# A change to a kernel

A Trainium2 kernel in raw Bass. Each change is traced through the code before it is run; then its result is given, and at the end why.

## The inputs

From the reference program:

~~~python
D_MODEL = 1024
BATCH = 1
SEQ = 256
DEPTH = 4
N_MIXERS = 3
FOX_HEADS = 16
FOX_HEAD_DIM = D_MODEL // FOX_HEADS
Q_BLOCK = 128
S5_GROUP = 16
S5_GROUPS = D_MODEL // S5_GROUP
S5_STATE = 64
SCAN_CHUNK = 128
POOL_WINDOWS = (2, 4, 8, 16)
POOL_GROUP = D_MODEL // len(POOL_WINDOWS)
D_FF = ((8 * D_MODEL + 3 * 256 - 1) // (3 * 256)) * 256
DN_ALPHA = (2.0 * DEPTH) ** 0.25
DN_BETA = (8.0 * DEPTH) ** -0.25
LN_EPS = 1e-5
N_FOX = (DEPTH + 2) // 3
N_S5 = (DEPTH + 1) // 3
N_POOL = DEPTH // 3
kernel_name = "fox_s5_pool_interleaved_deepnorm"
_drawn_inputs = setup_inputs
def setup_inputs(seed: int = 0) -> dict:
    key = jax.random.key(seed)
    ks = jax.random.split(key, 32)
    f32 = jnp.float32
    def nrm(k, shape, sc):
        return jax.random.normal(k, shape, f32) * sc
    d = D_MODEL
    a_im_base = math.pi * jnp.arange(S5_STATE, dtype=f32)
    return {
        "x": nrm(ks[0], (BATCH, SEQ, d), 1.0),
        "ln_g": 1.0 + nrm(ks[1], (DEPTH, 2, d), 0.02),
        "ln_b": nrm(ks[2], (DEPTH, 2, d), 0.02),
        "fox_w_qkv": nrm(ks[3], (N_FOX, d, 3 * d), d ** -0.5),
        "fox_w_f": nrm(ks[4], (N_FOX, d, FOX_HEADS), 0.1 * d ** -0.5),
        "fox_b_f": jax.random.uniform(ks[5], (N_FOX, FOX_HEADS), f32, 1.0, 6.0),
        "fox_w_o": nrm(ks[6], (N_FOX, d, d), DN_BETA * d ** -0.5),
        "s5_w_in": nrm(ks[7], (N_S5, d, d), d ** -0.5),
        "s5_a_re": -0.5 + nrm(ks[8], (N_S5, S5_GROUPS, S5_STATE), 0.01),
        "s5_a_im": a_im_base + nrm(ks[9], (N_S5, S5_GROUPS, S5_STATE), 0.01),
        "s5_log_dt": jax.random.uniform(ks[10], (N_S5, S5_GROUPS), f32, math.log(1e-3), math.log(1e-1)),
        "s5_b_re": nrm(ks[11], (N_S5, S5_GROUPS, S5_STATE, S5_GROUP), (2 * S5_GROUP) ** -0.5),
        "s5_b_im": nrm(ks[12], (N_S5, S5_GROUPS, S5_STATE, S5_GROUP), (2 * S5_GROUP) ** -0.5),
        "s5_c_re": nrm(ks[13], (N_S5, S5_GROUPS, S5_GROUP, S5_STATE), S5_STATE ** -0.5),
        "s5_c_im": nrm(ks[14], (N_S5, S5_GROUPS, S5_GROUP, S5_STATE), S5_STATE ** -0.5),
        "s5_d": nrm(ks[15], (N_S5, d), 1.0),
        "s5_w_glu": nrm(ks[16], (N_S5, d, 2 * d), DN_BETA * d ** -0.5),
        "s5_b_glu": nrm(ks[17], (N_S5, 2 * d), 0.02),
        "pool_w_in": nrm(ks[18], (N_POOL, d, d), d ** -0.5),
        "pool_w_grp": nrm(ks[19], (N_POOL, len(POOL_WINDOWS), POOL_GROUP, POOL_GROUP), POOL_GROUP ** -0.5),
        "pool_scale": 1.0 + nrm(ks[20], (N_POOL, d), 0.02),
        "pool_w_out": nrm(ks[21], (N_POOL, d, d), DN_BETA * d ** -0.5),
        "ffn_w1": nrm(ks[22], (DEPTH, d, D_FF), d ** -0.5),
        "ffn_w3": nrm(ks[23], (DEPTH, d, D_FF), d ** -0.5),
        "ffn_w2": nrm(ks[24], (DEPTH, D_FF, d), DN_BETA * D_FF ** -0.5),
    }
def setup_inputs(seed=0):
    import zlib
    import numpy as np
    out = dict(_drawn_inputs(seed))
    spreads = {}
    factors = {'fox_w_f': 37.087,
     's5_a_re': 64.0,
     's5_a_im': 64.0,
     's5_log_dt': 64.0,
     's5_b_re': 64.0,
     's5_b_im': 64.0,
     's5_c_re': 64.0,
     's5_c_im': 64.0,
     's5_b_glu': 28.294,
     'pool_scale': 76.324}
    for name, (base, spread) in spreads.items():
        noise = np.random.default_rng([zlib.crc32(name.encode()), seed]).standard_normal(out[name].shape)
        drawn = base * np.exp(spread * noise) if base else spread * noise
        out[name] = __import__('jax').numpy.asarray(drawn.astype(out[name].dtype))
    for name, factor in factors.items():
        out[name] = (out[name] * factor).astype(out[name].dtype)
    return out
~~~

## The kernel

This version passes the check below. Parts that the changes do not touch are left out, as marked.

~~~python
from contextlib import ExitStack
import numpy as np
import concourse.bass as bass
from concourse import mybir
F32 = mybir.dt.float32
F32R = mybir.dt.float32r
I32 = mybir.dt.int32
ALU = mybir.AluOpType
ACT = mybir.ActivationFunctionType
AX_X = mybir.AxisListType.X
P = 128
SEQ = 256
D = 1024
KC = D // P
TM = SEQ // P
HALF = 512
DEPTH = 4
D_FF = 2816
FCH = D_FF // P
HEADS, HD = 16, 64
# ... lines 21 to 25 left out
ALPHA = (2.0 * DEPTH) ** 0.25
LN_EPS = 1e-5
NEG = -1.0e30
RAW = 4
SPL = 4
# ... lines 31 to 36 stand in the diff
T_FFN = 3 * FCH
MIXERS = ("fox", "s5", "pool", "fox")
MIX_TILES = {"fox": T_FOX, "s5": T_S5, "pool": T_POOL}
# ... lines 40 to 47 left out
C_N = C_ID16 + GC
WIN_EDGE = SEQ
WIN_N = WIN_EDGE + P
# ... lines 51 to 55 left out
def constants():
# ... lines 57 to 67 left out
    for w, win in enumerate(WINDOWS):
        at = C_N + w * WIN_N
# ... lines 70 to 76 left out
def build(nc, t, layers=DEPTH, last_ffn=True):
    starts = []
    at = 0
    for l in range(layers):
        starts.append(at)
        at += MIX_TILES[MIXERS[l]] + T_FFN
    n_tiles = at
    n_ln = 2 * layers
    F0, S0 = starts[0] + T_FOX, starts[1]
# ... lines 86 to 91 stand in the diff
        place, before, held = [], [], {}
        for c in range(n_tiles):
            if c == QA_OUT:
                order = order[:2] + more[2:] + order[2:]
            if c == CT_LEFT:
                order = [p for p in order if p in first]
            if c == G0:
                order = first
            if c == CT_IN:
# ... lines 101 to 106 stand in the diff
            place.append(p)
            before.append(held.get(p))
            held[p] = c
        for c in (QA_OUT + 2, QA_OUT + 3, CT_IN, CT_IN + 1, CT_IN + 2, CT_IN + 3):
            before[c] = None
        return place, before
    place, before = ring()
    with ExitStack() as ctx:
        def sb(name, shape, dt=F32):
            return ctx.enter_context(nc.sbuf_tensor(name, shape, dt))
        def sem(name):
            return ctx.enter_context(nc.semaphore(name))
        def overlay(*specs):
            with ExitStack() as inner:
                return [inner.enter_context(nc.sbuf_tensor(n, s, d)) for n, s, d in specs]
        bank = [ctx.enter_context(nc.psum_tensor(f"bank{i}", [P, HALF], F32)) for i in range(8)]
# ... lines 123 to 137 left out
        raw = sb("raw", [P, RAW, D])
        whi = sb("whi", [P, SPL, D], F32R)
        wlo = sb("wlo", [P, SPL, D], F32R)
        x_tm = sb("x_tm", [P, TM, D])
# ... lines 142 to 149 left out
        silu = sb("silu", [P, SEQ])
        hval = sb("hval", [P, SEQ])
        with ExitStack() as inner:
            hhi = inner.enter_context(nc.sbuf_tensor("hhi", [P, 2, SEQ], F32R))
            hlo = inner.enter_context(nc.sbuf_tensor("hlo", [P, 2, SEQ], F32R))
        zg, = overlay(("zg", [HEADS, 4, SEQ], F32))
        sc_last, = overlay(("sc_last", [P, 2, 3 * P], F32))
        turn_sb = sb("turn_sb", [P, 2, HALF])
        _, h3hi, h3lo, h4hi, h4lo = overlay(("below_h3", [P, D], F32), ("h3hi", [P, SEQ], F32R), ("h3lo", [P, SEQ], F32R),
                                            ("h4hi", [P, SEQ], F32R), ("h4lo", [P, SEQ], F32R))
# ... lines 160 to 165 stand in the diff
                return h3hi[:, :], h3lo[:, :]
            if c == FCH - 1:
                return h4hi[:, :], h4lo[:, :]
            return hhi[:, c % 2, :], hlo[:, c % 2, :]
        ohi, olo = overlay(("ohi", [P, KC, SEQ], F32R), ("olo", [P, KC, SEQ], F32R))
        cosT, sinT = overlay(("cosT", [P, GROUPS, NBLK], F32), ("sinT", [P, GROUPS, NBLK], F32))
        sb("held", [P, 2 * KC * SEQ])
        ka, vt, sc, pT, ones, wf_hi, wf_lo = overlay(
            ("ka", [KQ, HEADS, SEQ], F32), ("vt", [P, TM, D], F32),
            ("sc", [P, 2, 3 * P], F32), ("pT", [P, 2, 3 * P], F32), ("ones", [HEADS, SEQ], F32),
            ("wf_hi", [P, KC, HEADS], F32R), ("wf_lo", [P, KC, HEADS], F32R))
        BT = sb("BT", [P, GROUPS, P])
        _, qa_first = overlay(("below_qa_first", [P, EXT * D], F32), ("qa_first", [KQ, HEADS, SEQ], F32))
# ... lines 179 to 185 left out
        def ahead_at(l, step):
            return AHEAD if l > 0 else min(step // 3, 2) if step < PAIRS else min(2 + step - PAIRS, AHEAD)
        ext_hi, ext_lo = ext[:, :, 0, :], ext[:, :, 1, :]
# ... lines 189 to 204 stand in the diff
            return toepA[:, g, :] if g < GROUPS // 2 else BT[:, g - GROUPS // 4, :]
        def after_fox(n):
            return n >= 0 and n % 2 == 0 and MIXERS[n // 2] == "fox"
# ... lines 208 to 224 left out
        raw_landed = [sem(f"raw_landed{i}") for i in range(RAW)]
        w_hi, w_lo, w_used = sem("w_hi"), sem("w_lo"), sem("w_used")
        small_landed, cst_landed, prm_landed, id_landed = sem("small_landed"), sem("cst_landed"), sem("prm_landed"), sem("id_landed")
        qa0_rows = sem("qa0_rows")
        wfhi_sb, wflo_sb, gate_c, mag_ready = sem("wfhi_sb"), sem("wflo_sb"), sem("gate_c"), sem("mag_ready")
        later_landed, x_landed, bglu_landed = sem("later_landed"), [sem("x0_landed"), sem("x1_landed")], sem("bglu_landed")
        ones_set, bhi_sb, blo_sb = sem("ones_set"), sem("bhi_sb"), sem("blo_sb")
        acc_read = sem("acc_read")
        sub_done, zeros_set = sem("sub_done"), sem("zeros_set")
        var_ready, std_ready = sem("var_ready"), sem("std_ready")
        xn_ready = [sem("xn0_ready"), sem("xn1_ready")]
        up_ps, hT_ps = sem("up_ps"), sem("hT_ps")
        xnT_ready, xhi_ready, xT_ready = sem("xnT_ready"), sem("xhi_ready"), sem("xT_ready")
        gb_landed = sem("gb_landed")
# ... lines 239 to 244 stand in the diff
        v_sb, q_sb, k_sb = sem("v_sb"), sem("q_sb"), sem("k_sb")
        s_ps, s_sb, e_sb, p_sb = sem("s_ps"), sem("s_sb"), sem("e_sb"), sem("p_sb")
        pT_ps, pT_sb, o_ps, ohi_sb, olo_sb = sem("pT_ps"), sem("pT_sb"), sem("o_ps"), sem("ohi_sb"), sem("olo_sb")
        prm_act, prm_dve = sem("prm_act"), sem("prm_dve")
        lam_ready, zz_ready, bc_scaled, b0_copied, turns = sem("lam_ready"), sem("zz_ready"), sem("bc_scaled"), sem("b0_copied"), sem("turns")
        wb_ps, bt_sb, bt_made, m_ps, m_sb, m_d, m_st, zero_st, tables = (
            sem(n) for n in ("wb_ps", "bt_sb", "bt_made", "m_ps", "m_sb", "m_d", "m_st", "zero_st", "tables"))
        u_ps, ug0_sb, ug1_sb = sem("u_ps"), sem("ug0_sb"), sem("ug1_sb")
        tp_ld = [sem(f"tp_ld{j}") for j in range(4)]
        u0_sb, u1_sb, uT_ps, uT_sb = sem("u0_sb"), sem("u1_sb"), sem("uT_ps"), sem("uT_sb")
        u2_ld = [sem("u2_ld0"), sem("u2_ld1")]
        by_n_ps, by_n_sb, by_n_sw = sem("by_n_ps"), sem("by_n_sb"), sem("by_n_sw")
        st_ps, st_sb, sw_ps, rot_sb, g_sb, gw_ps, hs_sb = (sem(n) for n in ("st_ps", "st_sb", "sw_ps", "rot_sb", "g_sb", "gw_ps", "hs_sb"))
        y_ps, y_sb, yT_ps, yhi_sb, ylo_sb = (sem(n) for n in ("y_ps", "y_sb", "yT_ps", "yhi_sb", "ylo_sb"))
        glu_ps, sig_sb = sem("glu_ps"), sem("sig_sb")
        win_landed, uh_ps, uh_sb = sem("win_landed"), sem("uh_ps"), sem("uh_sb")
        pool_ps, phi_sb, plo_sb = sem("pool_ps"), sem("phi_sb"), sem("plo_sb")
        pg_ps, zhi_sb, zlo_sb = sem("pg_ps"), sem("zhi_sb"), sem("zlo_sb")
# ... lines 263 to 301 left out
        def _(sp):
            sp.dma_start(cst[:, 0:P], t["consts"][:, 0:P]).then_inc(id_landed, 16)
            sp.dma_start(x_tm[:, 0, :], t["x"][0:P, :]).then_inc(x_landed[0], 16)
            for c in range(RAW):
# ... lines 306 to 308 left out
                if c == 1:
                    sp.dma_start(cst[:, P:], t["consts"][:, P:C_N]).then_inc(cst_landed, 16)
                    for dst, src in FIRST:
                        sp.dma_start(dst, src).then_inc(small_landed, 16)
            def toep_load(j):
                dst = toepA[:, 16 * j:16 * j + 16, :] if j < 2 else BT[:, 16 * (j - 1):16 * (j - 1) + 16, :]
                sp.dma_start(dst, t["toep"][:, j * 2 * D:(j + 1) * 2 * D].rearrange("p (g n) -> p g n", g=16)).then_inc(tp_ld[j], 16)
            def u_moves(h):
                sp.wait_ge(u1_sb, h + 1)
                for j in (2 * h, 2 * h + 1):
                    sp.dma_start(U2[32 * j + 16:32 * j + 32, :, :], u_tm[:, 1, 256 * j:256 * j + 256]).then_inc(u2_ld[h], 16)
            def toep_moves(T0):
                sp.wait_ge(m_st, 16 * 64)
                sp.wait_ge(w_used, T0 + KC)
                toep_load(0)
                toep_load(1)
                for j in (2, 3):
                    sp.wait_ge(by_n_ps, j)
                    toep_load(j)
                sp.wait_ge(by_n_ps, 4)
                for r in range(4):
# ... lines 330 to 340 stand in the diff
                    if MIXERS[l] == "pool" and at in range(MIX_TILES["pool"]):
# ... lines 342 to 351 stand in the diff
                    h, k = (c - T1) // 4, T1 + 2 * ((c - T1) % 4)
                    sp.dma_start(raw[:, c % RAW, :].rearrange("p (k d) -> p k d", k=2),
                                 t["w"][k:k + 2, :, h * HALF:(h + 1) * HALF].rearrange("k p d -> p k d")).then_inc(raw_landed[c % RAW], 16)
                else:
                    sp.dma_start(raw[:, c % RAW, :], t["w"][tile_at(c)]).then_inc(raw_landed[c % RAW], 16)
                if c == T1 + 4 + RAW:
                    u_moves(0)
                if c == T1 + KC + RAW - 1:
                    u_moves(1)
                    toep_moves(T1)
            sp.wait_ge(out_ready[1], 1)
            sp.dma_start(t["out"][P:SEQ, 0:HALF], x_tm[:, 1, 0:HALF]).then_inc(stored, 16)
        @block.gpsimd
        def _(pool):
            pool.wait_ge(cst_landed, 16)
            own = [0]
            def step(ins):
                own[0] += 1
                ins.then_inc(pool_own, 1)
                pool.wait_ge(pool_own, own[0])
            TT = nc.gpsimd.tensor_tensor
# ... lines 373 to 380 left out
            def s5_parameters():
# ... lines 382 to 414 left out
                step(TT(mag8[:, :], r(4), r(4), ALU.mult))
                nc.gpsimd.memset(r(31)[:, 0:1], 0.0).then_inc(lam_ready, 1)
            def s5_turns():
                pool.wait_ge(w_used, CT_LEFT)
# ... lines 419 to 421 left out
                step(TS(prm[:, 1, :], prm[:, 1, :], sgn, None, ALU.mult))
                nc.gpsimd.memset(cosT[:, :, 0:1], 1.0)
# ... lines 424 to 430 stand in the diff
                        bc = lambda v: v[:, gs].unsqueeze(2).to_broadcast([P, n_g, k])
                        e1, e2 = (slot[0][:, i * HALF:i * HALF + n_g * k].rearrange("p (g n) -> p g n", g=n_g) for i in range(2))
                        cmul(cosT[:, gs, k:2 * k], sinT[:, gs, k:2 * k], cosT[:, gs, 0:k], sinT[:, gs, 0:k], bc(a[0]), bc(a[1]), e1, e2)
                    if 2 * k < NBLK:
# ... lines 435 to 440 stand in the diff
                if kind == "fox":
                    if l > 0:
# ... lines 443 to 446 left out
                    if l == 0 and layers > 1:
                        s5_parameters()
                        step(nc.gpsimd.memset(slot[2][:, 0:D], 0.0))
                        for k in range(8):
                            pool.dma_start(t["toep"][:, k * D:(k + 1) * D], slot[2][:, 0:D]).then_inc(zero_st, 16)
                        pool.wait_ge(zero_st, 16 * 8)
                for k in range(2):
# ... lines 454 to 457 left out
                    if kind == "s5" and k == 1 and "pool" in MIXERS[:layers]:
# ... lines 459 to 461 left out
                    if n == 1 and layers > 1:
                        s5_turns()
                        for h in range(2):
                            pool.wait_ge(m_d, h + 1)
# ... lines 466 to 471 stand in the diff
            nxt = [0]
            own = [0]
            def step(ins):
                own[0] += 1
                ins.then_inc(act_own, 1)
                act.wait_ge(act_own, own[0])
            def hi(c):
                act.wait_ge(raw_landed[c % RAW], 16 * (c // RAW + 1))
                if before[c] is not None:
                    act.wait_ge(w_used, before[c] + 1)
                if c in (QA_OUT + 2, QA_OUT + 3):
                    act.wait_ge(s_ps, HEADS)
                if c == FAR:
# ... lines 485 to 491 stand in the diff
                    nxt[0] += 1
            def high(n, m, b):
                act.wait_ge(xnT_ready, nth(n, m, b))
                nc.scalar.activation(xhi[:, 2 * b:2 * b + 2, m * P:(m + 1) * P],
                                     xn_at(n, m, b).rearrange("p (k t) -> p k t", k=2), ACT.Copy).then_inc(xhi_ready, 1)
# ... lines 497 to 504 left out
            def m_half(h):
                for i in range(2):
                    act.wait_ge(m_ps, 2 * h + i + 1)
                    nc.scalar.copy(Msb[h][:, 4 * i:4 * i + 4, :], m_bank(h, i)[:, :].rearrange("p (g n) -> p g n", g=4)).then_inc(m_sb, 1)
# ... lines 509 to 530 left out
            def ffn(l, n):
                T0 = starts[l] + MIX_TILES[MIXERS[l]]
                E0 = FCH * l
                L = AHEAD if l > 0 else 0
                top = T0 + T_FFN + (AHEAD - 1 if l > 0 else 1)
                def split_to(c):
                    hi_to(min(c, top))
                def silu_half(m):
                    nc.scalar.activation(silu[:, :].rearrange("p (c f) -> p c f", c=2),
                                         up_half(n, m)[:, :].rearrange("p (c a f) -> p c a f", c=2, a=2)[:, :, 0, :], ACT.Silu).then_inc(silu_ready, 1)
# ... lines 541 to 563 stand in the diff
                act.wait_ge(h_ready, E0 + 1)
                silu_half(1)
                h_half(0)
                split_to(T0 + 6)
                h_half(1)
                if s5_here:
                    act.wait_ge(bc_scaled, 1)
                    nc.scalar.copy(BTs[:, :, STEP - 1, :], BA).then_inc(b0_copied, 1)
                for c in range(2, FCH):
# ... lines 573 to 578 left out
            def fox(l, f):
# ... lines 580 to 582 left out
                nc.scalar.activation(wf_hi[:, :, :], wf[:, f, :, :], ACT.Copy).then_inc(wfhi_sb, 1)
# ... lines 584 to 793 left out
            act.dma_start(t["out"][0:P, :], x_tm[:, 0, :]).then_inc(stored, 16)
            act.wait_ge(out_ready[1], 2)
            act.dma_start(t["out"][P:SEQ, HALF:D], x_tm[:, 1, HALF:D]).then_inc(stored, 16)
            act.wait_ge(stored, 16 * 3)
        @block.vector
        def _(dve):
# ... lines 800 to 802 left out
            def step(ins):
                own[0] += 1
                ins.then_inc(dve_own, 1)
                dve.wait_ge(dve_own, own[0])
            def mark(ins):
                own[0] += 1
                ins.then_inc(dve_own, 1)
            def marked():
# ... lines 811 to 817 stand in the diff
                    nxt[0] += 1
            def residual(n, m, j, src):
                if n > 0:
                    dve.wait_ge(xn_ready[m], 2 * n)
                cols = slice(j * HALF, (j + 1) * HALF)
# ... lines 823 to 828 stand in the diff
                mark(V.bn_stats(stats[:, j, :], x_tm[:, m, j * HALF:(j + 1) * HALF]))
            def low(n, m, b):
                dve.wait_ge(xhi_ready, nth(n, m, b) if n >= 0 else opened(m, b))
                pair, cols = slice(2 * b, 2 * b + 2), slice(m * P, (m + 1) * P)
                V.tensor_tensor(xlo[:, pair, cols], xn_at(n, m, b).rearrange("p (k t) -> p k t", k=2),
                                xhi[:, pair, cols].bitcast(F32), ALU.subtract).then_inc(xT_ready, 1)
            def opening():
                for i, (m, b) in enumerate(opening_order):
                    low(-1, m, b)
                    if i in (1, 5, 7):
                        lo_to((1, 5, 7).index(i))
            def ln(n, last_tile, ahead, glu=None, between=False):
# ... lines 841 to 854 left out
                def centred(m, j):
                    dve.wait_ge(var_ready, 2 * n + m + 1)
                    cols = slice(j * HALF, (j + 1) * HALF)
# ... lines 858 to 861 left out
                def shifted(m, j):
                    marked()
                    cols = slice(j * HALF, (j + 1) * HALF)
# ... lines 865 to 905 left out
            def ffn(l, n):
                T0 = starts[l] + MIX_TILES[MIXERS[l]]
                E0 = FCH * l
                L = AHEAD if l > 0 else 0
                top = T0 + T_FFN + (AHEAD - 1 if l > 0 else 1)
# ... lines 911 to 914 left out
                def split_to(c):
                    lo_to(min(c, top))
# ... lines 917 to 920 left out
                def gate_half(m):
                    dve.wait_ge(silu_ready, E0 + m + 1)
                    V.tensor_tensor(h_tm[m].rearrange("p (c f) -> p c f", c=2), up_half(n, m)[:, :].rearrange("p (c a f) -> p c a f", c=2, a=2)[:, :, 1, :],
                                    silu[:, :].rearrange("p (c f) -> p c f", c=2), ALU.mult).then_inc(h_ready, 1)
                def h_low(m):
                    dve.wait_ge(hhi_ready, E0 + m + 1)
                    cols = slice(m * P, (m + 1) * P)
# ... lines 928 to 941 stand in the diff
                    gate(c)
                    split_to(u + 4 + L)
                    if c < FCH - 1:
                        table_piece()
                    gate_lo(c)
# ... lines 947 to 956 stand in the diff
                h_low(0)
                scale(5)
                split_to(T0 + 6)
                h_low(1)
                scale(6)
                for c in range(2, FCH):
                    chunk(c)
# ... lines 964 to 966 left out
            def fox(l, f):
# ... lines 968 to 972 left out
                V.tensor_tensor(wf_lo[:, :, :], wf[:, f, :, :], wf_hi[:, :, :].bitcast(F32), ALU.subtract).then_inc(wflo_sb, 1)
# ... lines 974 to 1099 left out
            def s5_scale(part):
# ... lines 1101 to 1103 left out
                TT = V.tensor_tensor
# ... lines 1105 to 1129 left out
            def s5_tables(i):
# ... lines 1131 to 1138 left out
                TT = V.tensor_tensor
# ... lines 1140 to 1306 left out
        def _(pe):
            mm = nc.tensor.matmul
# ... lines 1309 to 1342 left out
            def tm_half(c, m, a_hi, a_lo, banks, first, last=False, lo_ready=None):
                cols = slice(m * P, (m + 1) * P)
# ... lines 1345 to 1353 left out
            def tm(c, a_hi, a_lo, banks, first, last, done=None):
                for m in range(TM):
                    ins = tm_half(c, m, a_hi, a_lo, banks, first, last)
                    if done is not None:
                        done(m, ins)
                return ins
# ... lines 1360 to 1378 left out
            def tm_end(n, acts, ready, banks=bank[0:4], swap=0, late=False):
                def product(i, b, lo_act, lo_w, stop=False):
                    c, a_hi, a_lo = acts[i]
                    cols, half = slice(b // 2 * P, (b // 2 + 1) * P), slice((b + swap) % 2 * HALF, ((b + swap) % 2 + 1) * HALF)
# ... lines 1383 to 1409 left out
            def used(ins):
                ins.then_inc(w_used, 1)
# ... lines 1412 to 1432 left out
            def four_tiles(T0, n, m):
# ... lines 1434 to 1442 left out
                def low(b):
# ... lines 1444 to 1461 left out
            def four_more(T0, m, out):
                w = (whi, wlo) if place[T0] == 0 else (ext_hi, ext_lo)
                out = out[:, :].rearrange("p (i f) -> p i f", i=4)
                cols = slice(m * P, (m + 1) * P)
                def product(kc, x, w, start=False, stop=False):
                    return mm(out, x[:, kc, cols], w[:, 0:4, kc * P:(kc + 1) * P], start=start, stop=stop)
                pe.wait_ge(w_hi, T0 + 4)
# ... lines 1469 to 1471 left out
                pe.wait_ge(w_lo, T0 + 4)
# ... lines 1473 to 1475 left out
            def ffn(l, n):
                T0 = starts[l] + MIX_TILES[MIXERS[l]]
                E0 = FCH * l
                acc = bank[0:4]
                def h_turned(m):
                    pe.wait_ge(h_ready, E0 + m + 1)
                    for c in range(2):
# ... lines 1483 to 1503 stand in the diff
                    for i in range(2):
                        if b >= 1:
# ... lines 1506 to 1509 left out
                s5_here = l == 0 and layers > 1
                pe.wait_ge(w_lo, T0 + 4)
                four_tiles(T0, n, 0).then_inc(up_ps, 1)
                four_tiles(T0, n, 1).then_inc(w_used, 4)
                h_turned(0)
# ... lines 1515 to 1526 stand in the diff
                    if s5_here and c == FCH - 2:
                        m_half(0)
                down(FCH - 4)
# ... lines 1530 to 1536 stand in the diff
                E1, E2 = PAIRS * f, HEADS * f
                def gate_logits():
                    pe.wait_ge(xT_ready, 8 * (n + 1) + 8 if n >= 0 else 8)
                    pe.wait_ge(wflo_sb, f + 1)
                    for kc in range(KC):
                        mm(bank[4][0:HEADS, 0:SEQ], wf_hi[:, kc, :], xhi[:, kc, :], start=(kc == 0), stop=False)
                        mm(bank[4][0:HEADS, 0:SEQ], wf_hi[:, kc, :], xlo[:, kc, :], start=False, stop=False)
                        ins = mm(bank[4][0:HEADS, 0:SEQ], wf_lo[:, kc, :], xhi[:, kc, :], start=False, stop=(kc == KC - 1))
                    ins.then_inc(gate_ps, 1)
                if n < 0:
                    used(tm_first(T0, bank[0:4]))
                    for c in range(1, KC):
                        pe.wait_ge(w_lo, T0 + c + 1)
# ... lines 1550 to 1571 left out
                acc = acc_banks("fox")
# ... lines 1573 to 1602 left out
                def outputs(p):
# ... lines 1604 to 1606 left out
                    for s in range(2):
                        h = 2 * p + s
                        pe.wait_ge(pT_sb, E2 + h + 1)
                        dst = slice(s * HD, (s + 1) * HD)
# ... lines 1611 to 1649 left out
            def s5(l, n):
                T0 = starts[l]
                def u_half(i, m, ready=False):
                    h, t = i // 4, T0 + i
                    dst, cols = bank[2 * h + m][:, :], slice(m * P, (m + 1) * P)
# ... lines 1655 to 1688 left out
                def states(j):
# ... lines 1690 to 1694 left out
                    for q in range(4):
                        at = j // 2 * HALF + q * P
# ... lines 1697 to 1814 left out
            def poolmix(l, n):
                T0 = starts[l]
                def pooled(p):
                    q, at = p // 2, (3 - p) * WIN_N
                    pe.wait_ge(uh_sb, 2 * q + 2)
                    for e in range(2):
                        cols = slice((2 * (p % 2) + e) * P, (2 * (p % 2) + e + 1) * P)
# ... lines 1822 to 1884 left out
def _pack(w):
# ... lines 1886 to 1888 left out
    def tm(a, kc):
        tiles.append(a[kc * P:(kc + 1) * P, :])
# ... lines 1891 to 1966 left out
~~~

## The check

Each version is built for the chip and then run in the instruction-level simulator with its race detector on. The run must end, and the outputs must be finite and agree with the reference within bounds. A version can fail by a data race, a semaphore race, a deadlock, NaN or inf, wrong values, a read of memory that it has not written, or a refusal by the build. The simulator fills memory that was never written with NaN and refuses most reads of bytes that still belong to an earlier tile.

## Change 1, to the kernel above

~~~diff
--- before.py
+++ after.py
@@ -31,6 +31,7 @@
 EXT = 4
 AHEAD = 4
 LAST = 3
+SEVEN = 8
 T_FOX = KC + 2 * PAIRS + KC
 T_S5 = KC + 2 * KC
 T_POOL = KC + 2 + KC
@@ -86,6 +87,18 @@
     G0, F1 = S0 + KC, S0 + T_S5
     QA_OUT, CT_LEFT, FAR, CT_IN = F0 - 4, F0 + 6, S0 + 1, F1 - 8
     SKIPS = (starts[2] - 40, starts[2] + 12, starts[3] + 12)
+    def up_at(l, c):
+        if l > 0 and c < FCH - 3:
+            return 2 * c if c < 2 else 6 * (c // 2) - 2 + 2 * (c % 2)
+        return 2 * c if c < 3 else 3 * c - 1 if c < FCH - 2 else 2 * c + FCH - 4
+    def down_at(l, c):
+        if l > 0 and c < 2 * SEVEN:
+            return 6 * (c // 2) + 8 + c % 2
+        if l > 0 and c < FCH - 4:
+            return 6 * SEVEN + 6 + c - 2 * SEVEN
+        return 6 + c if c < 2 else 3 * c + 4 if c < FCH - 4 else T_FFN - FCH + c
+    seven_of = {starts[l] + MIX_TILES[MIXERS[l]] + down_at(l, c): ((l - 1) * SEVEN + c // 2, c % 2)
+                for l in range(1, layers) for c in range(2 * SEVEN)}
     def ring():
         first, more = list(range(SPL)), list(range(SPL, SPL + EXT))
         order = first + more[:2]
@@ -101,6 +114,11 @@
                 order = more + order
             if c in SKIPS:
                 order = order[2:] + order[:2]
+            if c in seven_of:
+                pair, second = seven_of[c]
+                place.append(None)
+                before.append(c - 9 if pair % SEVEN == 0 else c - 5 - second)
+                continue
             p = SPL + EXT if c == FAR else order[0]
             if c != FAR:
                 order = order[1:] + [p]
@@ -160,6 +178,9 @@
         KQ = HD + HEADS
         _, qa_late = overlay(("below_qa_late", [P, 3 * 2 * D], F32), ("qa_late", [KQ, HEADS, SEQ], F32))
         _, far_hi, far_lo = overlay(("below_far", [P, 4 * 2 * D], F32), ("far_hi", [P, D], F32R), ("far_lo", [P, D], F32R))
+        _, hs_hi, hs_lo, hs, mix, sums, shi, slo = overlay(
+            ("below_seven", [P, 3 * 2 * D], F32), ("hs_hi", [P, 2, 8, P], F32R), ("hs_lo", [P, 2, 8, P], F32R), ("hs", [P, 8, P], F32),
+            ("mix", [P, 3, HALF], F32), ("sums", [P, 4, HALF], F32), ("shi", [P, 7, HALF], F32R), ("slo", [P, 7, HALF], F32R))
         slot = [sb(f"slot{i}", [P, 2 * D]) for i in range(5)]
         def h_buf(c):
             if c == FCH - 2:
@@ -189,16 +210,23 @@
         def qa_of(f):
             return (qa_first, qa_late)[f]
         h_tm = [slot[0][:, m * SEQ:(m + 1) * SEQ] for m in range(TM)]
+        def in_seven(c, w):
+            first = seven_of[c][1]
+            return w[:, first:2 * first + 1, :].rearrange("p a d -> p (a d)")
+        def width(c):
+            return HALF if c in seven_of and seven_of[c][1] == 0 else D
         def hi_of(c):
+            if c in seven_of:
+                return in_seven(c, shi)
             p = place[c]
             return whi[:, p, :] if p < SPL else ext_hi[:, p - SPL, :] if p < SPL + EXT else far_hi[:, :]
         def lo_of(c):
+            if c in seven_of:
+                return in_seven(c, slo)
             p = place[c]
             return wlo[:, p, :] if p < SPL else ext_lo[:, p - SPL, :] if p < SPL + EXT else far_lo[:, :]
-        def up_at(c):
-            return 2 * c if c < 3 else 3 * c - 1 if c < FCH - 2 else 2 * c + FCH - 4
-        def down_at(c):
-            return 6 + c if c < 2 else 3 * c + 4 if c < FCH - 4 else T_FFN - FCH + c
+        def h_count(l, c):
+            return c + 1 if l == 0 else FCH + (l - 1) * (FCH - 2 * SEVEN) + c - 2 * SEVEN + 1
         def acc_banks(kind):
             return [bank[4], bank[5], bank[2], bank[3]] if kind == "fox" else bank[0:4]
         def toep_of(g):
@@ -239,6 +267,9 @@
         silu_ready = sem("silu_ready")
         h_ready, hhi_ready, hlo_ready = sem("h_ready"), sem("hhi_ready"), sem("hlo_ready")
         dve_own, act_own, pool_own = sem("dve_own"), sem("act_own"), sem("pool_own")
+        sums_made, sum_hi, sum_lo = sem("sums_made"), sem("sum_hi"), sem("sum_lo")
+        hs_set, hs_hi_set, hs_lo_set = sem("hs_set"), sem("hs_hi_set"), sem("hs_lo_set")
+        m1_out, m2_read, m_read = sem("m1_out"), sem("m2_read"), sem("m_read")
         stored = sem("stored")
         out_ready = [sem("out0_ready"), sem("out1_ready")]
         gate_ps, gate_z, gate_l, ka_rows, qa_rows = sem("gate_ps"), sem("gate_z"), sem("gate_l"), sem("ka_rows"), sem("qa_rows")
@@ -330,11 +361,12 @@
                     at = r // 2 * D + r % 2 * HALF
                     sp.dma_start(bglu[32 * r:32 * r + 1, :], t["b_glu"][:, at:at + HALF]).then_inc(bglu_landed, 16)
             T1 = starts[1] if layers > 1 else n_tiles
-            ffn_order = [0] * T_FFN
-            for c in range(FCH):
-                ffn_order[up_at(c)] = max(3 * c - 1, 0)
-                ffn_order[up_at(c) + 1] = max(3 * c - 1, 0) + 1
-                ffn_order[down_at(c)] = min(3 * c + 4, T_FFN - 1)
+            ffn_order = [[0] * T_FFN for l in range(layers)]
+            for l in range(layers):
+                for c in range(FCH):
+                    ffn_order[l][up_at(l, c)] = max(3 * c - 1, 0)
+                    ffn_order[l][up_at(l, c) + 1] = max(3 * c - 1, 0) + 1
+                    ffn_order[l][down_at(l, c)] = min(3 * c + 4, T_FFN - 1)
             def tile_at(c):
                 for l in range(layers):
                     at = c - starts[l]
@@ -342,10 +374,12 @@
                         return starts[l] + (pool_order + [KC + 1, KC + 2 + 6, KC + 2 + 7, KC] + [KC + 2 + k for k in pool_order[2:]])[at]
                     at = c - starts[l] - MIX_TILES[MIXERS[l]]
                     if at in range(T_FFN):
-                        return c - at + ffn_order[at]
+                        return c - at + ffn_order[l][at]
                 return c
             for c in range(RAW, n_tiles):
                 sp.wait_ge(w_lo, c - RAW + 1)
+                if c - RAW in seven_of:
+                    sp.wait_ge(sums_made, 2 * seven_of[c - RAW][0] + 2)
                 for dst, src in LATER.get(c - KC - RAW, []):
                     sp.dma_start(dst, src).then_inc(later_landed, 16)
                 if T1 <= c < T1 + KC:
@@ -424,7 +458,7 @@
                 step(nc.gpsimd.memset(sinT[:, :, 0:1], 0.0))
                 for k in (1, 2, 4, 8, 16):
                     if 2 * k == NBLK:
-                        pool.wait_ge(w_used, F0 + up_at(FCH - 4))
+                        pool.wait_ge(w_used, F0 + up_at(0, FCH - 4))
                     n_g = min(GROUPS, HALF // k)
                     for g0 in range(0, GROUPS, n_g):
                         gs = slice(g0, g0 + n_g)
@@ -435,6 +469,19 @@
                         cmul(sq[0], sq[1], a[0], a[1], a[0], a[1], r(0), r(1))
                         a, sq = sq, a
                 nc.gpsimd.memset(slot[0][:, 0:1], 0.0).then_inc(turns, 1)
+            def weight_sums(l, p):
+                a = starts[l] + MIX_TILES[MIXERS[l]] + down_at(l, 2 * p)
+                i = (l - 1) * SEVEN + p
+                for c in (a, a + 1):
+                    pool.wait_ge(raw_landed[c % RAW], 16 * (c // RAW + 1))
+                b11, b12 = (raw[:, a % RAW, j * HALF:(j + 1) * HALF] for j in range(2))
+                b21, b22 = (raw[:, (a + 1) % RAW, j * HALF:(j + 1) * HALF] for j in range(2))
+                if i > 0:
+                    pool.wait_ge(sum_lo, 2 * i)
+                step(TT(sums[:, 0, :], b12, b11, ALU.subtract))
+                TT(sums[:, 1, :], b22, b12, ALU.subtract).then_inc(sums_made, 1)
+                step(TT(sums[:, 2, :], b22, sums[:, 0, :], ALU.subtract))
+                TT(sums[:, 3, :], sums[:, 2, :], b21, ALU.subtract).then_inc(sums_made, 1)
             n = 0
             for l in range(layers):
                 kind = MIXERS[l]
@@ -466,6 +513,9 @@
                             for s in range(STEP):
                                 for j in range(4):
                                     pool.dma_start(*toep_block(s, j, h)).then_inc(m_st, 16)
+                    if k == 1 and l > 0:
+                        for p in range(SEVEN):
+                            weight_sums(l, p)
                     n += 1
         @block.scalar
         def _(act):
@@ -485,7 +535,7 @@
                     act.wait_ge(tables, 1)
                 if CT_IN <= c < CT_IN + EXT:
                     act.wait_ge(y_ps, 4)
-                nc.scalar.activation(hi_of(c), raw[:, c % RAW, :], ACT.Copy).then_inc(w_hi, 1)
+                nc.scalar.activation(hi_of(c), raw[:, c % RAW, 0:width(c)], ACT.Copy).then_inc(w_hi, 1)
             def hi_to(c):
                 while nxt[0] <= min(c, n_tiles - 1):
                     hi(nxt[0])
@@ -541,23 +591,71 @@
                 def h_half(m):
                     act.wait_ge(hT_ps, TM * l + m + 1)
                     nc.scalar.activation(hhi[:, :, m * P:(m + 1) * P], bank[6 + m][:, 0:SEQ].rearrange("p (c t) -> p c t", c=2), ACT.Copy).then_inc(hhi_ready, 1)
-                def chunk(c):
-                    u = T0 + up_at(c)
-                    split_to(u + 3 + L)
-                    act.wait_ge(w_used, u + 1)
+                def silu_of(c):
+                    act.wait_ge(h_ready, E0 + c)
+                    act.wait_ge(w_used, T0 + up_at(l, c) + 1)
                     nc.scalar.activation(silu[:, :], bank[4][:, 0:SEQ], ACT.Silu).then_inc(silu_ready, 1)
-                    split_to(u + 4 + L)
-                    if c == 2:
-                        act.wait_ge(w_used, T0 + down_at(0) + 1)
+                def h_high(c):
+                    if l == 0 and c == 2:
+                        act.wait_ge(w_used, T0 + down_at(l, 0) + 1)
+                    if l > 0 and c == FCH - 4:
+                        act.wait_ge(w_used, T0 + down_at(l, c - 2) + 1)
                     act.wait_ge(h_ready, E0 + c + 1)
                     nc.scalar.activation(h_buf(c)[0], hval[:, :], ACT.Copy).then_inc(hhi_ready, 1)
+                def chunk(c):
+                    u = T0 + up_at(l, c)
+                    split_to(u + 3 + L)
+                    silu_of(c)
+                    split_to(u + 4 + L)
+                    h_high(c)
                     split_to(u + 5 + L)
+                def pair_high(p):
+                    i = (l - 1) * SEVEN + p
+                    act.wait_ge(hs_set, i + 1)
+                    nc.scalar.activation(hs_hi[:, p % 2, :, :].rearrange("p a t -> p (a t)"), hs[:, :, :].rearrange("p a t -> p (a t)"),
+                                         ACT.Copy).then_inc(hs_hi_set, 1)
+                def sums_high(p, h):
+                    act.wait_ge(sums_made, 2 * ((l - 1) * SEVEN + p) + h + 1)
+                    nc.scalar.activation(shi[:, 3 + 2 * h:5 + 2 * h, :].rearrange("p a d -> p (a d)"),
+                                         sums[:, 2 * h:2 * h + 2, :].rearrange("p a d -> p (a d)"), ACT.Copy).then_inc(sum_hi, 1)
+                def with_sevens():
+                    silu_half(0)
+                    split_to(T0 + 5)
+                    act.wait_ge(w_used, T0 + 4)
+                    act.wait_ge(h_ready, E0 + 1)
+                    silu_half(1)
+                    split_to(T0 + 7)
+                    pair_high(0)
+                    for p in range(SEVEN):
+                        at = T0 + up_at(l, 2 * p + 2)
+                        split_to(at + 5)
+                        sums_high(p, 0)
+                        silu_of(2 * p + 2)
+                        sums_high(p, 1)
+                        split_to(at + 7)
+                        if p == SEVEN - 1:
+                            h_high(2 * p + 2)
+                        silu_of(2 * p + 3)
+                        split_to(at + 8)
+                        if p == SEVEN - 1:
+                            h_high(2 * p + 3)
+                        else:
+                            pair_high(p + 1)
+                        split_to(at + 9)
+                    act.wait_ge(w_used, T0 + down_at(l, 2 * SEVEN - 1) + 1)
+                    nc.scalar.copy(mix[:, 0, :], bank[1][:, :]).then_inc(m1_out, 1)
+                    for c in range(2 * SEVEN + 2, FCH):
+                        chunk(c)
+                    split_to(top)
                 def bt_block(b):
                     for i in range(2):
                         act.wait_ge(wb_ps, 2 * b + i + 1)
                         nc.scalar.copy(BT[:, 8 * b + 4 * i:8 * b + 4 * i + 4, :], bank[6 + i][:, :].rearrange("p (g n) -> p g n", g=4)).then_inc(bt_sb, 1)
                 s5_here = l == 0 and layers > 1
                 act.wait_ge(up_ps, l + 1)
+                if l > 0:
+                    with_sevens()
+                    return
                 silu_half(0)
                 split_to(T0 + 5)
                 act.wait_ge(w_used, T0 + 4)
@@ -811,7 +909,7 @@
                 dve.wait_ge(dve_own, own[0])
             def lo(c):
                 dve.wait_ge(w_hi, c + 1)
-                V.tensor_tensor(lo_of(c), raw[:, c % RAW, :], hi_of(c).bitcast(F32), ALU.subtract).then_inc(w_lo, 1)
+                V.tensor_tensor(lo_of(c), raw[:, c % RAW, 0:width(c)], hi_of(c).bitcast(F32), ALU.subtract).then_inc(w_lo, 1)
             def lo_to(c):
                 while nxt[0] <= min(c, n_tiles - 1):
                     lo(nxt[0])
@@ -823,6 +921,9 @@
                 if n == 1 and m == 1 and layers > 1:
                     V.scalar_tensor_tensor(x_tm[:, m, cols], x_tm[:, m, cols], ALPHA, src, ALU.mult, ALU.add).then_inc(acc_read, 1)
                     dve.wait_ge(acc_read, j + 1)
+                    return
+                if n % 2 == 1 and n > 1:
+                    step(V.tensor_tensor(x_tm[:, m, cols], src, x_tm[:, m, cols], ALU.add))
                     return
                 step(V.scalar_tensor_tensor(x_tm[:, m, cols], x_tm[:, m, cols], ALPHA, src, ALU.mult, ALU.add))
             def measure(m, j):
@@ -928,14 +1029,104 @@
                     V.tensor_tensor(hlo[:, :, cols], bank[6 + m][:, 0:SEQ].rearrange("p (c t) -> p c t", c=2),
                                     hhi[:, :, cols].bitcast(F32), ALU.subtract).then_inc(hlo_ready, 1)
                 def gate(c):
+                    if l > 0 and c < 2 * SEVEN and c % 2 == 0:
+                        dve.wait_ge(hs_lo_set, (l - 1) * SEVEN + c // 2)
+                    if l > 0 and c > 2 * SEVEN:
+                        dve.wait_ge(hlo_ready, h_count(l, c - 1))
+                    dst = hs[:, 2 * (c % 2):2 * (c % 2) + 2, :].rearrange("p a t -> p (a t)") if l > 0 and c < 2 * SEVEN else hval[:, :]
                     dve.wait_ge(silu_ready, E0 + c + 1)
-                    dve.wait_ge(w_used, T0 + up_at(c) + 2)
-                    V.tensor_tensor(hval[:, :], bank[5][:, 0:SEQ], silu[:, :], ALU.mult).then_inc(h_ready, 1)
+                    dve.wait_ge(w_used, T0 + up_at(l, c) + 2)
+                    V.tensor_tensor(dst, bank[5][:, 0:SEQ], silu[:, :], ALU.mult).then_inc(h_ready, 1)
                 def gate_lo(c):
-                    dve.wait_ge(hhi_ready, E0 + c + 1)
+                    dve.wait_ge(hhi_ready, h_count(l, c))
                     V.tensor_tensor(h_buf(c)[1], hval[:, :], h_buf(c)[0].bitcast(F32), ALU.subtract).then_inc(hlo_ready, 1)
+                def h_block(m):
+                    dve.wait_ge(hT_ps, TM * l + m + 1)
+                    mark(V.tensor_copy(hs[:, m:m + 3:2, :], bank[6 + m][:, 0:SEQ].rearrange("p (c t) -> p c t", c=2)))
+                def pair_sums(p):
+                    if p == 0:
+                        marked()
+                    else:
+                        dve.wait_ge(h_ready, E0 + 2 * p + 2)
+                    mark(V.tensor_tensor(hs[:, 4, :], hs[:, 1, :], hs[:, 3, :], ALU.add))
+                    mark(V.tensor_tensor(hs[:, 5, :], hs[:, 0, :], hs[:, 1, :], ALU.subtract))
+                    marked()
+                    step(V.tensor_tensor(hs[:, 6, :], hs[:, 4, :], hs[:, 0, :], ALU.subtract))
+                    V.tensor_tensor(hs[:, 7, :], hs[:, 2, :], hs[:, 6, :], ALU.subtract).then_inc(hs_set, 1)
+                def pair_low(p):
+                    dve.wait_ge(hs_hi_set, (l - 1) * SEVEN + p + 1)
+                    V.tensor_tensor(hs_lo[:, p % 2, :, :].rearrange("p a t -> p (a t)"), hs[:, :, :].rearrange("p a t -> p (a t)"),
+                                    hs_hi[:, p % 2, :, :].rearrange("p a t -> p (a t)").bitcast(F32), ALU.subtract).then_inc(hs_lo_set, 1)
+                def sums_low(p, h):
+                    dve.wait_ge(sum_hi, 2 * ((l - 1) * SEVEN + p) + h + 1)
+                    V.tensor_tensor(slo[:, 3 + 2 * h:5 + 2 * h, :].rearrange("p a d -> p (a d)"), sums[:, 2 * h:2 * h + 2, :].rearrange("p a d -> p (a d)"),
+                                    shi[:, 3 + 2 * h:5 + 2 * h, :].rearrange("p a d -> p (a d)").bitcast(F32), ALU.subtract).then_inc(sum_lo, 1)
+                def x_at(m, j):
+                    return x_tm[:, m, j * HALF:(j + 1) * HALF]
+                def second_product(p):
+                    dve.wait_ge(w_used, T0 + down_at(l, 2 * p + 1) + 1)
+                    if p == 0:
+                        V.scalar_tensor_tensor(x_at(0, 0), x_at(0, 0), ALPHA, bank[5][:, :], ALU.mult, ALU.add).then_inc(m2_read, 1)
+                    else:
+                        dve.wait_ge(m2_read, (l - 1) * SEVEN + p)
+                        V.tensor_tensor(x_at(0, 0), bank[5][:, :], x_at(0, 0), ALU.add).then_inc(m2_read, 1)
+                def first_sums():
+                    dve.wait_ge(w_used, T0 + down_at(l, 2 * SEVEN - 1) + 1)
+                    dve.wait_ge(m2_read, l * SEVEN)
+                    mark(V.tensor_tensor(x_at(0, 0), bank[1][:, :], x_at(0, 0), ALU.add))
+                    dve.wait_ge(m1_out, l)
+                    mark(V.tensor_tensor(mix[:, 1, :], bank[2][:, :], mix[:, 0, :], ALU.add))
+                    mark(V.scalar_tensor_tensor(x_at(0, 1), x_at(0, 1), ALPHA, bank[0][:, :], ALU.mult, ALU.add))
+                    marked()
+                    V.tensor_tensor(mix[:, 2, :], bank[3][:, :], mix[:, 1, :], ALU.add).then_inc(m_read, 1)
+                def other_sums():
+                    dve.wait_ge(m_read, l)
+                    mark(V.tensor_tensor(x_at(0, 1), x_at(0, 1), mix[:, 1, :], ALU.add))
+                    for j in range(2):
+                        mark(V.scalar_tensor_tensor(x_at(1, j), x_at(1, j), ALPHA, mix[:, 2, :], ALU.mult, ALU.add))
+                    marked()
+                    mark(V.tensor_tensor(x_at(0, 1), bank[7][:, :], x_at(0, 1), ALU.add))
+                    mark(V.tensor_tensor(x_at(1, 0), x_at(1, 0), bank[6][:, :], ALU.subtract))
+                    mark(V.tensor_tensor(x_at(1, 1), bank[7][:, :], x_at(1, 1), ALU.add))
+                    marked()
+                def with_sevens():
+                    gate_half(0)
+                    split_to(T0 + 5)
+                    gate_half(1)
+                    h_block(0)
+                    split_to(T0 + 6)
+                    h_block(1)
+                    pair_sums(0)
+                    split_to(T0 + 7)
+                    pair_low(0)
+                    for p in range(SEVEN):
+                        at = T0 + up_at(l, 2 * p + 2)
+                        if p > 0:
+                            second_product(p - 1)
+                        split_to(at + 5)
+                        sums_low(p, 0)
+                        sums_low(p, 1)
+                        gate(2 * p + 2)
+                        split_to(at + 7)
+                        if p == SEVEN - 1:
+                            gate_lo(2 * p + 2)
+                        split_to(at + 8)
+                        gate(2 * p + 3)
+                        if p < SEVEN - 1:
+                            pair_sums(p + 1)
+                            pair_low(p + 1)
+                        else:
+                            gate_lo(2 * p + 3)
+                        split_to(at + 9)
+                    second_product(SEVEN - 1)
+                    first_sums()
+                    for c in range(2 * SEVEN + 2, FCH):
+                        chunk(c)
+                        if c == 2 * SEVEN + 2:
+                            other_sums()
+                    split_to(top)
                 def chunk(c):
-                    u = T0 + up_at(c)
+                    u = T0 + up_at(l, c)
                     split_to(u + 3 + L)
                     if c < FCH - 1:
                         table_piece()
@@ -947,10 +1138,13 @@
                     split_to(u + 5 + L)
                     if c < FCH - 1:
                         table_piece()
-                    dve.wait_ge(hlo_ready, E0 + c + 1)
+                    dve.wait_ge(hlo_ready, h_count(l, c))
                 def scale(part):
                     if tables_here:
                         s5_scale(part)
+                if l > 0:
+                    with_sevens()
+                    return
                 gate_half(0)
                 split_to(T0 + 5)
                 gate_half(1)
@@ -1483,21 +1677,36 @@
                         ins = nc.tensor.transpose(bank[6 + m][:, c * P:(c + 1) * P], h_tm[m][:, c * P:(c + 1) * P], ident)
                     ins.then_inc(hT_ps, 1)
                 def up1(c):
-                    u = T0 + up_at(c)
+                    u = T0 + up_at(l, c)
                     pe.wait_ge(w_lo, u + 1)
                     if c > 2:
                         pe.wait_ge(silu_ready, E0 + c)
                     used(fm(u, bank[4][:, 0:SEQ], xhi, xlo))
                 def up3(c):
-                    u = T0 + up_at(c) + 1
+                    u = T0 + up_at(l, c) + 1
                     pe.wait_ge(w_lo, u + 1)
                     pe.wait_ge(h_ready, E0 + c)
+                    if l > 0 and c % 2 == 0 and 4 <= c <= 2 * SEVEN + 2:
+                        pe.wait_ge(m2_read, (l - 1) * SEVEN + c // 2 - 1)
                     used(fm(u, bank[5][:, 0:SEQ], xhi, xlo))
                 def down(c):
-                    t = T0 + down_at(c)
+                    t = T0 + down_at(l, c)
                     pe.wait_ge(w_lo, t + 1)
-                    pe.wait_ge(hlo_ready, E0 + (2 if c < 2 else c + 1))
-                    used(tm(t, hhi[:, c % 2, :], hlo[:, c % 2, :], acc, c == 0, False))
+                    pe.wait_ge(hlo_ready, 2 if l == 0 and c < 2 else h_count(l, c))
+                    used(tm(t, hhi[:, c % 2, :], hlo[:, c % 2, :], acc, c == (2 * SEVEN if l > 0 else 0), False))
+                def seven(p):
+                    t, i = T0 + down_at(l, 2 * p), (l - 1) * SEVEN + p
+                    pe.wait_ge(w_lo, t + 2)
+                    pe.wait_ge(hs_lo_set, i + 1)
+                    pe.wait_ge(sum_lo, 2 * i + 2)
+                    for a, w, b in ((0, 0, 1), (7, 2, 0), (3, 6, 6), (4, 3, 7), (6, 5, 2), (5, 4, 3), (2, 1, 5)):
+                        if b == 5:
+                            pe.wait_ge(h_ready, E0 + 2 * p + 4)
+                        mm(bank[b][:, :], hs_hi[:, p % 2, a, :], shi[:, w, :], start=p == 0 or b == 5, stop=False)
+                        low = mm(bank[b][:, :], hs_hi[:, p % 2, a, :], slo[:, w, :], start=False, stop=False)
+                        last = mm(bank[b][:, :], hs_lo[:, p % 2, a, :], shi[:, w, :], start=False, stop=p == SEVEN - 1 or b == 5)
+                    used(low)
+                    used(last)
                 def bt_block(b):
                     pe.wait_ge(bt_made, b + 1)
                     pe.wait_ge(b0_copied, 1)
@@ -1515,12 +1724,19 @@
                 up1(2)
                 h_turned(1)
                 up3(2)
-                down(0)
-                down(1)
+                if l == 0:
+                    down(0)
+                    down(1)
                 for c in range(3, FCH):
                     up1(c)
                     up3(c)
-                    if c < FCH - 3:
+                    if l > 0 and c % 2 == 1 and c <= 2 * SEVEN + 1:
+                        seven(c // 2 - 1)
+                    if l > 0 and c == 2 * SEVEN + 2:
+                        pe.wait_ge(m_read, l)
+                        down(c - 2)
+                        down(c - 1)
+                    if l == 0 and c < FCH - 3:
                         down(c - 1)
                     if s5_here and 5 <= c < 13:
                         bt_block(c - 5)
@@ -1530,7 +1746,7 @@
                 t, h = T0 + T_FFN - 3, FCH - 3
                 def ready(i):
                     pe.wait_ge(w_lo, t + i + 1)
-                    pe.wait_ge(hlo_ready, E0 + h + i + 1)
+                    pe.wait_ge(hlo_ready, h_count(l, h + i))
                 tm_end(n + 1, [(t + i,) + h_buf(h + i) for i in range(3)], ready)
             def fox(l, f, n):
                 T0 = starts[l]
~~~

### Trace

1. The hunks, in order.
- `SEVEN = 8`; `up_at`/`down_at` take `l`; `seven_of` maps 16 down tiles per layer l>0 to (pair, second).
- `ring()`: seven tiles get no place, with `before` = c-9 or c-5-second.
- Overlay `hs_hi, hs_lo, hs, mix, sums, shi, slo` over `slot[...]`; `in_seven`, `width`, `h_count`; nine new semaphores.
- SP: per-layer `ffn_order`; raw reuse also waits on `sums_made`.
- Pool: `weight_sums` reads `raw` and writes `sums`.
- ACT: `silu_of`, `h_high`, `pair_high`, `sums_high`, `with_sevens`; copies bank[1] to `mix`.
- DVE: `residual` drops ALPHA for n = 3, 5, 7; pair sums, `second_product`, `first_sums`, `other_sums`.
- PE: `seven` writes banks 1, 0, 6, 7, 2, 3, 5; new waits on `m2_read` and `m_read`.

2. Tile order for l>0. `up_at`: 0, 2, then c=2→4, 3→6, 4→10, 5→12, ..., 16→46, 17→48, 18→52, 19→56, 20→58, 21→60. `down_at`: pair p at 6p+8 and 6p+9 (8..51), 16→54, 17→55, 18..21→62..65. All 66 positions are covered once. PE issues up16, up17, seven(7), up18, down16, down17, up19..21, down18, which is tile order. So `w_used` counts stay aligned, with two increments per `seven`.

3. Space and bytes. In floats per partition: 6144 + 2048 + 2048 + 1024 + 1536 + 2048 + 3584 + 3584 = 22016, or 88064 bytes. The five slots cover 10240 floats, so the overlay runs 11776 floats further, over hhi-region successors `held` (4096), the `ka...` overlay base and `BT` (GROUPS·128 = 8192). Offsets: hs_hi 6144–8192 (slot3), hs_lo 8192–10240 (slot4), hs/mix/part of sums in `held` (10240–14336), sums to 14848, shi/slo 14848–22016. `held` follows `slot`, since the overlays between take no space. `BT` spans 14336–22528, so the overlay ends inside BT and short of `ext`. The peak does not grow. BT, ka and ohi belong to the mixers, which are finished before the FFN of l>0.

4. Is the algebra right? hs 0..3 are A11, A21, A12, A22 (chunk 2p token halves, then chunk 2p+1). S1=A21+A22 (4), S3=A11−A21 (5), S2=S1−A11 (6), hs7=A12−S2=S4. shi: 0=B11, 1=B12, 2=B21 (the slice `1:3` is overwritten order-wise as follows). The first tile has `w[:, 0:1]`, width HALF, giving B11. The second has `w[:, 1:3]`, giving slot1=B21 and slot2=B22. Sums: 3=T1=B12−B11, 4=T3=B22−B12, 5=T2=B22−T1, 6=T4=T2−B21.
 Products: bank1=A11B11=P1; bank0=S4·B22=P3; bank6=A22·T4=P4; bank7=S1T1=P5; bank2=S2T2=P6; bank3=S3T3=P7; bank5=A12·B21=P2. Winograd's form: C11=P1+P2, U2=P1+P6, U3=U2+P7, C12=U2+P5+P3, C21=U3−P4, C22=U3+P5. The code gives x(0,0) αx+ΣP2+P1, x(0,1) αx+bank0+mix1+bank7, x(1,0) αx+mix2−bank6, x(1,1) αx+mix2+bank7. All match, and `residual` then adds only the direct chunks 16..21.

5. PSUM flags. Each product owns a whole bank. `start=p == 0 or b == 5` is correct, and `down(16)` restarts acc with first=True.

6. bank[1]: two engines read it. ACT does `act.wait_ge(w_used, T0 + down_at(l, 15) + 1)` and then `nc.scalar.copy(mix[:, 0, :], bank[1])`. DVE's `first_sums` waits on the same `w_used` value and on `m2_read, l*SEVEN`, then issues `tensor_tensor(x_at(0,0), bank[1], ...)`. Only after that line does it wait `m1_out`. Does anything order the ACT read and the DVE read? `m2_read` comes from DVE itself. Before the copy, ACT's last work was `split_to(at+9)`, and DVE's waits on `w_hi` cover only instructions earlier than the copy. After the copy, ACT runs chunk(18), which DVE waits on only later. Nothing orders the two. Both start from one event: the ACT copy at once, the DVE read one instruction later. The Trainium skill, page "PSUM — Partial Sum Buffer", states that two engines on one bank and quadrant collide, reads against reads included, giving status 1004 and wrong data. This is an unordered pair present on every schedule, first at layer 1.

7. Earlier places, which could fail first. Banks 6/7: seven(0) writes them after `hs_lo_set ≥ i+1`, which follows `pair_sums(0)` and its `marked()` over both `h_block` reads. Banks 0–3 at seven(0): the `up_half` reads are done via `h_ready`, which `h_turned` waits on. The residual reads precede the LN on which four_tiles depends.

8. bank[5]. Product b=5 waits `h_ready, E0+2p+4`, that is gate(2p+3). `up3(2p+4)` waits `m2_read ≥ (l-1)·8+p+1`: c=4 needs 1, c=18 needs 8. Closed.

9. `hs` reuse. gate(2p+2) waits `hs_lo_set ≥ i+1`, which is pair_low(p), itself after pair_high(p). gate(2p+3) and pair_sums follow that wait. hs_hi[p%2] is rewritten by pair_high(p+2) after silu_of(2p+5). That wait on `w_used` of a tile beyond seven(p)'s tiles closes it.

10. shi/slo reuse. Slots 0–2: for pair p>0 the first tile c=6p+8 has before=c−5 and waits `w_used ≥ 6p+4`, which covers seven(p−1)'s second tile 6p+3. The second tile has c−6, the same value. Slots 3–6: `sums_high(p)` follows `split_to(at+5)` with at+5 = 6p+9, so it sits behind that wait; `sums_low` waits `sum_hi`. `sums` itself is rewritten after `sum_lo ≥ 2i`.

11. Deadlock? On ACT, trip p: hi up to 6p+9 needs seven(p−1) done. seven(p−1) needs gate(2p+1), pair_low(p−1) and sums of p−1, all from earlier trips. Pool needs raw tiles a and a+1 landed, which needs `w_lo` of a−3. SP frees slot a only after `sums_made 2i+2`, which needs `sum_lo 2i` from the earlier trip. `split_to(at+8)` reaches tile a+4, after sums_high(p,1). For p=0, `before` = T0−1 needs the mixer finished. The preceding LN's lookahead is in lines left out.

12. `h_count`. Layer 0 gives 22 increments: h_half counts 2, plus 20. Each later layer gives 6, for c=16..21, and h_count(1,16)=23. The mixers do not use these semaphores in the printed lines. `hval` reuse is guarded by `hlo_ready, h_count(l, c-1)`. c=18 into hhi[0] waits on down16.

13. `other_sums` reads banks 6/7 after `m_read`; PE next writes them after the LN. `down(16)` waits `m_read`, which is issued after the `marked()` covering banks 0–2 and fires on the bank[3] read. ACT's bank[1] copy is covered through `m1_out`.

14. Weighing. Indices, counts, algebra and space close. The one open fault is the unordered ACT and DVE reads of bank[1] in step 6, because the `m1_out` wait stands one line after the DVE read. Whether the detector counts a read-read pair is not stated in the Trainium skill. The check's list does name PSUM bank conflicts, so the forecast is a bank conflict at the end of layer 1's sevens.

Verdict before the run: it fails with a data race (chance of passing: 27 in 100).

### Result

The version failed with a data race.

~~~text
PsumBankConflict: PSUM bank conflict (core 0): DVE READ(bank1) and the earlier Activation READ(bank1) both use PSUM bank 1, partitions 0-31, and nothing orders them: the earlier instruction is Activation instruction #448 and engine DVE is only synchronized with Activation instructions through #447.
Prior Instruction I-2527 : ACT TensorCopy wait:S[w_used]>=174 out=[dt.float32@mix_set:[[1536, 128], [1, 512]]] in=[dt.float32@bank1_set:[[512, 128], [1, 512]]]  update:S[m1_out]++1
Current Instruction I-5100 : DVE TensorTensor wait:S[m2_read]>=8 out=[dt.float32@x_tm_set:[[2048, 128], [1, 512]]] in=[dt.float32@bank1_set:[[512, 128], [1, 512]], dt.float32@x_tm_set:[[2048, 128], [1, 512]]] op=AluOpType.add  update:S[dve_own]++1
~~~

## Trying a fix

Step 6 found it: I-2527 is ACT's `mix` copy and I-5100 is the first add in `first_sums`, both reading bank1 with `m1_out` waited on only afterwards. The message's `w_used` 174 and `m2_read` 8 order neither read. The repair needs `m1_out` before that add.

~~~diff
--- before.py
+++ after.py
@@ -1074,6 +1074,6 @@
                     dve.wait_ge(w_used, T0 + down_at(l, 2 * SEVEN - 1) + 1)
                     dve.wait_ge(m2_read, l * SEVEN)
+                    dve.wait_ge(m1_out, l)
                     mark(V.tensor_tensor(x_at(0, 0), bank[1][:, :], x_at(0, 0), ALU.add))
-                    dve.wait_ge(m1_out, l)
                     mark(V.tensor_tensor(mix[:, 1, :], bank[2][:, :], mix[:, 0, :], ALU.add))
                     mark(V.scalar_tensor_tensor(x_at(0, 1), x_at(0, 1), ALPHA, bank[0][:, :], ALU.mult, ALU.add))
~~~

ACT's copy raises `m1_out` once per layer above 0, so the count `l` holds, and the copy depends on no later DVE work, so no cycle appears. `down(16)` still follows both reads through `m_read`. No space or arithmetic changes. The remaining risk is a second fault in layers 2 and 3, or in mixer lines left out that share bytes with the overlay; the printed counts close, which makes a pass more likely than not. Chance of passing: 68 in 100.

The patched version passed the check.

The run confirms that the moved `m1_out` wait closes the conflict and that nothing further fails in the check, the other layers included; the patched version was not run on a chip. It cures the fault. It gives up no lawful overlap: the `bank[0]` and `bank[2]` updates already stood after that wait, and only the `bank[1]` read joins them. The printed lines show no second place to mend.

## Why change 1 failed

The rule that decides the case is in the Trainium skill, page "PSUM — Partial Sum Buffer": two different engines on one bank and quadrant at once collide, a ScalarE read against a VectorE read included.

Before the change, the printed FFN lines ordered each pair of ACT and DVE readers. `gate_half` waits `silu_ready` before it reads the `up_half` bank that `silu_half` read, and `h_low` waits `hhi_ready` before it reads the `bank[6 + m]` that `h_half` read. The ACT copy for `mix` is the new second reader that had no such wait in front of DVE's read.

A chip would be harmed whenever the two reads overlap: that page reports status 1004 and wrong data for colliding readers.

The trace in hindsight. The trace's verdict was right, and step 6 decided it. The message settles step 14's doubt: the detector counts a read against a read. Step 14 was false in one point: the check's list names a data race but does not name PSUM bank conflicts. Step 4's first listing of `shi` (1=B12, 2=B21) was also false; its later reading, slot 1 = B21 and slot 2 = B22, is what `in_seven` gives. Step 11's `before` = T0−1 holds only for the first tile of pair 0; the second has T0.

Step 3 took `GROUPS` = 64, whose definition is left out. The eight calls of `bt_block`, each filling eight groups of `BT`, support it, and with it the 8192 for `BT` and the overlay's end inside it. The place of `ext` is left out. Step 7's `up_half` banks, step 11's lookahead and step 12's semaphore use by the mixers also rest on left-out lines. The patched version leaves all of these unchanged and passes, so the check meets no fault there.

To carry over. When a change makes two engines access one PSUM bank and quadrant, reads included, check that a wait on completion, direct or through a chain of waits, orders one access before the other. A shared wait on the producer does not order two readers.
